# A change to a kernel

A Trainium2 kernel in raw Bass. Each change is traced through the code before it is run; then its result is given, and at the end why.

## The inputs

From the reference program:

~~~python
D_MODEL = 1024
BATCH = 1
SEQ = 256
DEPTH = 1
HEAD_DIM = 64
FOX_HEADS = 8
NSA_HEADS = 8
NSA_KV_HEADS = 2
CMP_BLOCK = 32
CMP_STRIDE = 16
CMP_HIDDEN = 256
SLC_BLOCK = 64
SLC_TOPK = 16
WINDOW = 512
Q_BLOCK = 128
N_GROUPS = 4
EXPERTS_PER_GROUP = 4
N_EXPERTS = N_GROUPS * EXPERTS_PER_GROUP
TOP_K_IN_GROUP = 2
D_EXPERT = 512
RMS_EPS = 1e-6
NEG_INF = -1e30
FORCE_SCORE = 1e4
FOX_W = FOX_HEADS * HEAD_DIM
NSA_W = NSA_HEADS * HEAD_DIM
NSA_KV_W = NSA_KV_HEADS * HEAD_DIM
IN_COLS = (FOX_W, FOX_W, FOX_W, FOX_HEADS,
           NSA_W, NSA_KV_W, NSA_KV_W, NSA_KV_W, NSA_KV_W, NSA_KV_W, NSA_KV_W, 3 * NSA_HEADS,
           D_MODEL, D_MODEL)
D_IN = sum(IN_COLS)
DEPTH_2 = 2
EXPAND = 2
MIX_WIDTH = EXPAND * D_MODEL
HG_WIDTH = MIX_WIDTH // 2
HG_HEAD_DIM = 128
HG_HEADS = HG_WIDTH // HG_HEAD_DIM
HG_CHUNK = 64
ATT_WIDTH = MIX_WIDTH - HG_WIDTH
ATT_HEAD_DIM = 64
ATT_HEADS = ATT_WIDTH // ATT_HEAD_DIM
ATT_KV_HEADS = max(1, ATT_HEADS // 8)
WINDOW_2 = 128
def setup_inputs(seed=0):
    out = dict(first_inputs(seed))
    for name, value in second_inputs(seed + 1).items():
        if name != "x":
            out[name + "_2"] = value
    return out
def setup_inputs(seed=0):
    import zlib
    import numpy as np
    out = dict(_drawn_inputs(seed))
    spreads = {}
    factors = {'norm_mix_g': 3.344,
     'fox_q_g': 8.0,
     'fox_k_g': 8.0,
     'nsa_q_g': 8.0,
     'nsa_k_g': 8.0,
     'cmp_k_pos': 3.819,
     'b_group': 22.898,
     'b_router': 30.946,
     'lb_param_2': 50.584,
     'sinks_2': 21.055,
     'cmp_v_pos': 5.132,
     'norm_ffn_g': 3.996,
     'g_pre_2': 4.814,
     'g_post_2': 7.105,
     'g_head_2': 7.11}
    for name, (base, spread) in spreads.items():
        noise = np.random.default_rng([zlib.crc32(name.encode()), seed]).standard_normal(out[name].shape)
        drawn = base * np.exp(spread * noise) if base else spread * noise
        out[name] = jnp.asarray(drawn.astype(out[name].dtype))
    for name, factor in factors.items():
        out[name] = (out[name] * factor).astype(out[name].dtype)
    return out
~~~

## The kernel

This version passes the check below. Parts that the changes do not touch are left out, as marked.

~~~python
from contextlib import ExitStack
import numpy as np
import concourse.bass as bass
from concourse import mybir
from concourse.alu_op_type import AluOpType as ALU
ACT = mybir.ActivationFunctionType
F32 = mybir.dt.float32
F32R = mybir.dt.float32r
U32 = mybir.dt.uint32
I32 = mybir.dt.int32
AX = mybir.AxisListType.X
P = 128
# ... lines 13 to 29 left out
PANEL = 4096
HALF = PANEL // 2
RING = 4
# ... lines 33 to 39 left out
N_PANELS = PN_L2 + LAYERS * L2_PANELS
Z5 = 288
PRM = {}
# ... lines 43 to 98 left out
class Piece:
    def __init__(self, number, load, part, cols, hi, lo, hi_count, lo_count, buf, free):
        self.number, self.load, self.part, self.cols = number, load, part, cols
        self.hi, self.lo, self.hi_count, self.lo_count = hi, lo, hi_count, lo_count
        self.buf, self.free = buf, free
def weight_pieces(halves):
    pieces, hi_n, lo_n = [], {"act": 0, "dve": 0}, {"dve": 0, "pool": 0}
    apart = {2 * (T_L2 + L2_TAKES * (l + 1)) - APART + i: PIECES + i for l in range(LAYERS) for i in range(APART)}
    used_by, turn = {}, 0
    for load, (_, cols, engines) in enumerate(halves):
        for part, (hi, lo) in enumerate(engines or ()):
            hi_n[hi] += 1
            lo_n[lo] += 1
            n = len(pieces)
            buf = apart.get(n, turn % PIECES)
            turn += n not in apart
            pieces.append(Piece(n, load, part, cols, hi, lo, hi_n[hi], lo_n[lo], buf, used_by.get(buf, -2) // 2 + 1))
            used_by[buf] = n
    assert len(pieces) == 2 * N_TAKES
    return pieces
def at_takes(table, jobs):
# ... lines 120 to 126 left out
    for take in table:
        def place(x):
            return order.index("turn_late" if x[0] == "turn" and x[1] in behind_weigh else x[0])
        mine = sorted((x for x in table[take] if x[0] in order), key=place)
        table[take] = [x for x in table[take] if x[0] not in order] + mine
def beside_block1():
# ... lines 133 to 142 left out
    table[30].insert(table[30].index(("compress", 2)), ("weigh_now", 7))
# ... lines 144 to 167 left out
    def wait_ge(self, sem, n):
        if n > self.seen.get(sem.name, 0):
            self.engine.wait_ge(sem, n)
            self.seen[sem.name] = n
# ... lines 172 to 183 left out
def build(nc, panels, x_in, prm_in, lay_in, pre_in, post_in, head_in, c1_in, c2_in, out):
    ctx = ExitStack()
    with ctx:
        V, A, T, G = nc.vector, nc.scalar, nc.tensor, nc.gpsimd
        pe, dve, act, pool, sp = Queue(T), Queue(V), Queue(A), Queue(G), Queue(nc.sync)
# ... lines 189 to 198 left out
        ring = sb("ring", RING * HALF)
# ... lines 200 to 242 left out
        def prmc(name, a=0, b=None):
            lo, hi = PRM[name]
            return prm[:, lo + a:(hi if b is None else lo + b)]
# ... lines 246 to 259 left out
        ntri = c1("ntri")
        fx, fsum = buf_b[:, 0:2 * P], buf_b[:, 2 * P:2 * P + S]
        cq = stat[:, 112:128].rearrange("p (a h) -> p a h", a=TT)
        ng = stat[:, 128:176].rearrange("p (a c h) -> p a c h", a=TT, c=3)
        kv2 = buf_c[:, 0:1024].rearrange("p (c g t) -> p c g t", c=2, g=2)
        blk = [buf_d[:, c * 1024:(c + 1) * 1024].rearrange("p (m g n) -> p m g n", m=16, g=2) for c in range(2)]
        kc_bd, vc_bd = buf_c[:, 1024:1088], buf_c[0:64, 1088:1216]
        Q, K, FG = gates[:, 0:2048], gates[:, 2048:4096], buf_d[:, :]
        level_mask = c2("level").bitcast(U32).rearrange("p (l t) -> p l t", l=LEVELS)
        def heads(c, n):
            return z3[:, :, c:c + n * HD].rearrange("p a (h d) -> p a h d", h=n)
        def operand(lo_col, n):
            return op_hi[:, lo_col:lo_col + n], op_lo[:, lo_col:lo_col + n]
        def sem(name):
            return ctx.enter_context(nc.semaphore(name))
        ld_first = sem("ld_first")
        ld_x, ld_x1, ld_prm, ld_c1, ld_lay, ld_c2, ld_pre, ld_post, st_out = (
            sem("ld_" + n) for n in ("x", "x1", "prm", "c1", "lay", "c2", "pre", "post", "out"))
        slot_ld = [sem(f"slot_ld{s}") for s in range(RING)]
        w_hi_done = {"act": sem("w_hi_act"), "dve": sem("w_hi_dve")}
        w_lo_done = {"dve": sem("w_lo_dve"), "pool": sem("w_lo_pool")}
        taken = sem("taken")
        tok_mm = sem("tok_mm")
        out_free = [sem("out_free0"), sem("out_free1")]
        dve_step, act_step, pool_step = sem("dve_step"), sem("act_step"), sem("pool_step")
        norm_sq, norm_ms, norm_rs, norm_x, norm_T, norm_hi, norm_lo = (
            sem("norm_" + n) for n in ("sq", "ms", "rs", "x", "T", "hi", "lo"))
        ffn_mm, ffn_sq, ffn_ms, ffn_rs, ffn_x, ffn_T, ffn_hi, ffn_lo = (
            sem("ffn_" + n) for n in ("mm", "sq", "ms", "rs", "x", "T", "hi", "lo"))
        x_new = sem("x_new")
        head_ms, head_rs, heads_done = sem("head_ms"), sem("head_rs"), sem("heads_done")
        side_T, side = sem("side_T"), sem("side")
        forget_x, forget_l, forget, forget_b = (sem("forget_" + n) for n in ("x", "l", "f", "b"))
        bound_x, bound_e, bounds = sem("bound_x"), sem("bound_e"), sem("bounds")
        route_w, route_hi, route_lo = sem("route_w"), sem("route_hi"), sem("route_lo")
        nsa_gate = sem("nsa_gate")
        gate_on, za_on = sem("gate_on"), sem("za_on")
        score_mm, score_in, score_max, score_p = (sem("score_" + n) for n in ("mm", "in", "max", "p"))
        turn_mm, turn_out, weighed = sem("turn_mm"), sem("turn_out"), sem("weighed")
        value_mm, value_out, value_hi = sem("value_mm"), sem("value_out"), sem("value_hi")
        cmp_mm, cmp_v, cmp_a, cmp_z, cmp_blk, cmp_ms, cmp_rs, cmp_n, cmp_s, cmp_f = (
            sem("cmp_" + n) for n in ("mm", "v", "a", "z", "blk", "ms", "rs", "n", "s", "f"))
        up_hi, up_lo, mix, mix_hi, mix_lo = (sem(n) for n in ("up_hi", "up_lo", "mix", "mix_hi", "mix_lo"))
        logit_mm, logit_T, route_mm, soft_in, soft_e, own, rank_mm, flagged, chosen, weights, sel_T, sel_out, row_mm, rows = (
            sem(n) for n in ("logit_mm", "logit_T", "route_mm", "soft_in", "soft_e", "own", "rank_mm", "flagged", "chosen", "weights",
                             "sel_T", "sel_out", "row_mm", "rows"))
        rs_hi, rs_lo, comb_mm, comb = sem("rs_hi"), sem("rs_lo"), sem("comb_mm"), sem("comb")
        xg_hi, xg_lo, gated, hidden, hid_T, hid_hi, hid_lo, group_out = (
            sem(n) for n in ("xg_hi", "xg_lo", "gated", "hidden", "hid_T", "hid_hi", "hid_lo", "group_out"))
        group_hi, back_mm = sem("group_hi"), sem("back_mm")
        f_ld, f_T, f_x, f_mm, f_gate, f_hid, f_turn, f_hidT, f_w, f_add = (
            sem("full_" + n) for n in ("ld", "T", "x", "mm", "gate", "hid", "turn", "hidT", "w", "add"))
        roped, swa_T, swa_q, swa_k = sem("roped"), sem("swa_T"), sem("swa_q"), sem("swa_k")
        qf_sig, qf_ready = sem("qf_sig"), sem("qf_ready")
        level_mm, level_qk, level_am, am_zero = sem("level_mm"), sem("level_qk"), sem("level_am"), sem("am_zero")
        cross_mm, upper, hg_mm, hg_out = sem("cross_mm"), sem("upper"), sem("hg_mm"), sem("hg_out")
        hg_ms, hg_rs, hg_done = (sem(n) for n in ("hg_ms", "hg_rs", "hg_done"))
        split_hi, split_lo = sem("split_hi"), sem("split_lo")
        back_T, back_hi, back_lo = sem("back_T"), sem("back_hi"), sem("back_lo")
        tail_mm, tail_sq, tail_y, tail_ms, tail_rs = (sem("tail_" + n) for n in ("mm", "sq", "y", "ms", "rs"))
        pre_sq, pre_ms, pre_rs, pre_x, pre_T, pre_hi, pre_lo = (
            sem("pre_" + n) for n in ("sq", "ms", "rs", "x", "T", "hi", "lo"))
        dv, ac, po = Steps(dve_step), Steps(act_step), Steps(pool_step)
        halves = weight_halves()
        pieces = weight_pieces(halves)
        beside = beside_block1()
        for l in range(LAYERS):
            beside.update(beside_layer(l))
        raw_at = [i for i, h in enumerate(halves) if h[2] is None]
        def hi_of(p):
            if p.buf >= PIECES:
                return w_apart[:, (p.buf - PIECES) * PIECE:(p.buf - PIECES + 1) * PIECE]
            return w_hi[:, p.buf * PIECE:p.buf * PIECE + p.cols]
        def lo_of(p):
            if p.buf >= PIECES:
                return w_apart[:, (p.buf - PIECES + APART) * PIECE:(p.buf - PIECES + APART + 1) * PIECE]
            return w_lo[:, p.buf * PIECE:p.buf * PIECE + p.cols]
        def raw_of(p):
            c = p.load % RING * HALF + p.part * PIECE
            return ring[:, c:c + p.cols]
# ... lines 340 to 346 stand in the diff
                return n
            l, r = divmod(t - T_L2, L2_TAKES)
            return min(n + min(APART, max(0, r - 56)), 2 * (T_L2 + L2_TAKES * (l + 1)) + 1)
        def tt(o, a, b, op):
            return V.tensor_tensor(o, a, b, op)
        def ts(o, a, s1, s2, op0, op1=None):
            return V.tensor_scalar(o, a, s1, s2, op0, op1) if op1 is not None else V.tensor_scalar(o, a, s1, None, op0)
        def rstd_in(o, ss, n):
            return V.tensor_scalar(o, ss, 1.0 / n, EPS, ALU.mult, ALU.add)
        def rstd_pow(o):
            e = minus_half[0:o.shape[0], 0:1]
            for _ in o.shape[2:]:
                e = e.unsqueeze(2)
            return G.tensor_tensor(o, o, e.to_broadcast(list(o.shape)), ALU.pow)
        def norm_at(a, k):
            b, n = (2 + k // 4, k % 4) if a else (4 + k // 2, k % 2)
            return ps[:, b, n * P:(n + 1) * P]
        def job_stats(job):
            b0 = 192 + 32 * (job % 2)
            mx, ng_, sm, ex, rec = (stat[:, b0 + 4 * i:b0 + 4 * i + 4] for i in range(5))
            return mx, ng_, sm, ex, rec
        def s_of(job):
            return s_buf[:, job % 2 * 768:(job % 2 + 1) * 768]
        def fox_rows(k):
            c = k % 2 * S
            return fox_hi[:, k * S:(k + 1) * S], fox_lo[k // 2][:, c:c + S]
        def att_rows(k, a):
            c = a * D + k * P
            return att_hi[:, c:c + P], att_lo[:, a, ZQA + k * P:ZQA + (k + 1) * P]
        def ends(job):
            return (job - L1_JOBS) % SWA_PAIRS - SWA_PAIRS + 2 if job >= L1_JOBS else -1
        def value_of(job):
            c = S if ends(job) == 1 else 0
            return ps[:, 6, c:c + S]
        def pt_of(job):
            return pt_buf[:, job % 2 * 768:(job % 2 + 1) * 768]
        def side_bank(n):
            return 3 if n == 1 else 7
        def feature_at(t0, t):
            return (t - t0) // 2 % 2, (t - t0) % 2
        place_r = [384]
        def small(n):
            place_r[0] += n
            return stat[:, place_r[0] - n:place_r[0]]
        def small3(n):
            return small(2 * n).rearrange("p (a n) -> p a n", a=TT)
        lg = small3(20)
        e16 = lg[:, :, 4:20].rearrange("p a (g j) -> p a g j", g=4)
        ge, gr, goh, gm, gi = small3(4), small(2), small3(4), small(2), small(2)
        goh2 = goh.rearrange("p a g -> p (a g)")
        rank, over, most, comb2 = small(8), small(4), small(1), small(32)
        wr3 = wr[:, :].rearrange("p (k n) -> p k n", k=KT)
        lg_T = buf_c[0:64, 0:TT * S]
        pg, ein, pe_, pr_, pn, oh1, m1, i1 = small(2), small3(4), small3(4), small(2), small3(4), small3(4), small(2), small(2)
        sel4 = small(32).rearrange("p (a g j) -> p a g j", a=TT, g=4)
        pn2, oh2, m2, i2, msum, smx = small3(4), small3(4), small(2), small(2), small(2), small(2)
        assert place_r[0] <= 704
        comb_g = stat[:, 704:768]
        first = c1("first").unsqueeze(1).to_broadcast([P, TT, 4])
        sel = sel_r[:, :].bitcast(F32)
        rows_in = gates[:, :]
        rin = rows_in.rearrange("p (g k n) -> p k g n", g=4, k=KT)
        sg, hid = buf_c[:, 1024:2048], buf_d[:, 0:1024]
        pick_hi, pick_lo = zin_r[:, 0:TT * D], zin_r[:, TT * D:2 * TT * D]
        full_x, full_w, full_g, full_hT = zin[:, 4096:5120], gates[:, :], buf_d[:, 1024:1536], buf_d[:, 1536:2048]
        full_h, full_c = buf_c[:, 0:512], zin[:, 6144:6176]
        full_order = [(e, m) for e in range(N_EXP) for m in range(3)]
        def lay_of(l, a, b):
            return lay[:, l * PL_W + a:l * PL_W + b]
        def q_of(j):
            return Q[:, j * 1024:(j + 1) * 1024]
        def k_of(j):
            return K[:, j * 1024:(j + 1) * 1024]
        def am_of(j):
            return buf_c[:, j * 1024:(j + 1) * 1024].rearrange("p (n t) -> p n t", n=8)
        def expert_take(r):
            for kind, starts in (("gate", GATE_AT), ("up", UP_AT), ("down", DOWN_AT)):
                for j, r0 in enumerate(starts):
                    if r0 <= r < r0 + 4:
                        return kind, j, r - r0
        def sp_program():
            sp.wait_ge(ld_first, 16)
# ... lines 429 to 443 stand in the diff
            for a in range(TT):
                sp.wait_ge(x_new, 14 + 2 * a)
                nc.sync.dma_start(out[0, a * P:(a + 1) * P, :], x3[:, a, :]).then_inc(st_out, 16)
            sp.wait_ge(st_out, 32)
        def pe_program():
            def mm3(o, l, r, start, stop):
                T.matmul(o, l[0], r[0], start=start, stop=False)
                T.matmul(o, l[0], r[1], start=False, stop=False)
                return T.matmul(o, l[1], r[0], start=False, stop=stop)
            def turn128(o, a, n=P):
                return T.transpose(o, a, ident[0:n, 0:n])
            def weights_of(t, h=1):
                two = pieces[2 * t:2 * t + 2]
                for p in two[:h + 1]:
                    pe.wait_ge(w_lo_done[p.lo], p.lo_count)
                return [(hi_of(p), lo_of(p)) for p in two]
            def norm_turns(a):
                for k in range(KT):
                    pe.wait_ge(norm_x, 2 * a + k // 4 + 1)
                    m = turn128(norm_at(a, k), scr[:, a * D + k * P:a * D + (k + 1) * P])
                    if k % 2 and (a == 0 or k % 4 == 3):
                        m.then_inc(norm_T, 1)
            def rows_ready(n, k, a):
                if n == 0:
                    pe.wait_ge(norm_lo, 8 * a + k + 1)
                else:
                    pe.wait_ge(pre_lo, 4 * (n - 2) + 2 * a + k // 4 + 1)
            def token_half(w, i, a, cols, per, n, uses):
                ks = 2 * per
                if i == 0:
                    pe.wait_ge(out_free[a], uses)
                for j in range(ks):
                    k = ks * i + j
                    rows_ready(n, k, a)
                    c = j % per * cols
                    m = mm3(ps[:, a, 0:cols], (hi3[:, k, a * P:(a + 1) * P], lo3[:, k, a * P:(a + 1) * P]),
                            tuple(x[:, c:c + cols] for x in w[j // per]), k == 0, k == KT - 1)
                if a == 0 and ks * (i + 1) == KT:
                    m.then_inc(tok_mm, 1)
                if a == 1:
                    m.then_inc(taken, 1)
            def token_take(t, i, cols, per, n, uses):
                w = weights_of(t)
                for a in range(TT):
                    token_half(w, i, a, cols, per, n, uses)
            def pre_turns(l, a):
                for c in range(2):
                    pe.wait_ge(pre_x, 4 * l + 2 * a + c + 1)
                    for i in range(4):
                        o = a * D + (4 * c + i) * P
                        m = turn128(ps[:, 4 + 2 * a + c, i * P:(i + 1) * P], scr[:, o:o + P])
                    m.then_inc(pre_T, 1)
            def first_panel(l, t0, uses):
                for i in range(4):
                    if i == 3 and l == 0:
                        pre_turns(l, 1)
                    token_half(weights_of(t0 + i), i, 0, PIECE, 1, 2 + l, uses)
                if l:
                    pre_turns(l, 1)
                for i in range(4):
                    token_half(weights_of(t0 + i), i, 1, PIECE, 1, 2 + l, uses)
            def last_takes(l, t0):
                def product(a, k, h):
                    w = weights_of(t0 + k - KT + 6, h)
                    pe.wait_ge(back_lo, 4 * l + k // 2 + 1)
                    return mm3(ps[:, 4 + 2 * a + h, :], (hi3[:, k, a * P:(a + 1) * P], lo3[:, k, a * P:(a + 1) * P]),
                               w[h], False, k == KT - 1)
                for h in range(2):
                    for k in range(KT - 6, KT):
                        m = product(0, k, h)
                    m.then_inc(tail_mm, 1)
                if l + 1 < LAYERS:
                    for k in range(KT - 6, KT - 1):
                        product(1, k, 0)
                        product(1, k, 1).then_inc(taken, 1)
                    pre_turns(l + 1, 0)
                    product(1, KT - 1, 0).then_inc(tail_mm, 1)
                    product(1, KT - 1, 1).then_inc(taken, 1)
                    return
                for h in range(2):
# ... lines 524 to 574 left out
            def scores(job):
# ... lines 576 to 580 left out
                elif job < L1_JOBS:
# ... lines 582 to 595 left out
                for a, lo, n in ((1, 0, S), (0, S, P)):
                    for e in range(2):
                        half = slice(e * HD, (e + 1) * HD)
                        m = T.matmul(ps[:, 2 + e, lo:lo + n], q(a)[half, :], k[half, 0:n], start=True, stop=plain)
                    if plain:
                        continue
                    for e in range(2):
                        half = slice(e * HD, (e + 1) * HD)
                        head = ident[half, e * HD + job:e * HD + job + 1].to_broadcast([HD, P])
                        m = T.matmul(ps[:, 2 + e, lo:lo + n], head, fsum[half, 0:n], start=False, stop=True)
# ... lines 606 to 613 left out
            def values(job):
# ... lines 615 to 618 left out
                elif job < L1_JOBS:
# ... lines 620 to 629 left out
            def compress(step):
# ... lines 631 to 638 left out
                elif step == 2:
                    return
                elif step < 5:
# ... lines 642 to 644 left out
                    for load in raw_at[2 * h:2 * h + 2]:
                        pe.wait_ge(*landed(load))
                        w1.append(ring[:, load % RING * HALF:(load % RING + 1) * HALF].rearrange("p (m n) -> p m n", m=8))
# ... lines 648 to 652 left out
                elif step == 5:
# ... lines 654 to 656 left out
                elif step == 6:
# ... lines 658 to 665 left out
                elif step == 7:
                    pe.wait_ge(cmp_n, 1)
                    m = turn128(ps[0:64, 7, 0:64], scr[0:64, 768:832], 64)
                elif step == 8:
# ... lines 670 to 674 left out
                elif step < 11:
# ... lines 676 to 686 left out
                m.then_inc(cmp_mm, 1)
# ... lines 688 to 977 left out
            for t in range(T_MOE, T_L2):
# ... lines 979 to 981 left out
                if t - T_MOE in SELECT_AT:
                    select_turns(SELECT_AT.index(t - T_MOE))
# ... lines 984 to 987 left out
            for l in range(LAYERS):
# ... lines 989 to 992 left out
                for t in range(t0 + 4, t0 + L_ATT):
# ... lines 994 to 996 left out
                    elif r < L_ZA:
                        token_take(t, r - L_KV, 256, 2, 2 + l, uses + 2)
                    elif r < L_IH:
# ... lines 1000 to 1014 left out
        def dve_program():
            fed = [0]
            def feed(n):
                for p in pieces[fed[0]:n]:
                    if p.hi == "dve":
                        dve.wait_ge(*landed(p.load, p.part))
                        dve.wait_ge(taken, p.free)
                        V.tensor_copy(hi_of(p), raw_of(p)).then_inc(w_hi_done["dve"], 1)
                    if p.lo == "dve":
                        dve.wait_ge(w_hi_done[p.hi], p.hi_count)
                        tt(lo_of(p), raw_of(p), hi_of(p).bitcast(F32), ALU.subtract).then_inc(w_lo_done["dve"], 1)
# ... lines 1026 to 1145 left out
            def scores_out(job):
# ... lines 1147 to 1152 left out
                if job < FOX_JOBS:
                    dve.wait_ge(side, 5)
                    for a, lo, n in ((1, 0, S), (0, S, P)):
                        for e in range(2):
                            c = slice(e * 384 + lo, e * 384 + lo + n)
                            i = V.scalar_tensor_tensor(sc[:, c], ps[:, 2 + e, lo:lo + n], cq[:, a, 2 * job + e:2 * job + e + 1],
                                                       c1("causal")[:, c], ALU.add, ALU.add)
                elif job < L1_JOBS:
# ... lines 1161 to 1180 left out
            def weigh(job):
# ... lines 1182 to 1195 left out
                for e in range(2):
                    for a, lo, n in ((0, S, P), (1, 0, S)):
                        c = slice(e * 384 + lo, e * 384 + lo + n)
                        m = ts(sc[:, c], sc[:, c], rec[:, 2 * a + e:2 * a + e + 1], None, ALU.mult)
                m.then_inc(weighed, 1)
            def values_out(job):
                o = value_of(job)
                dve.wait_ge(value_mm, job + (2 if ends(job) == 0 else 1))
                if job < FOX_JOBS:
                    hi, lo = fox_rows(job)
                    dve.wait_ge(value_hi, job + 1)
                    tt(lo, o, hi.bitcast(F32), ALU.subtract).then_inc(value_out, 1)
# ... lines 1208 to 1254 left out
            def compress(step):
                if step in (0, 1):
                    dve.wait_ge(cmp_mm, step + 1)
# ... lines 1258 to 1261 left out
                elif step == 2:
# ... lines 1263 to 1272 left out
                elif step == 5:
                    dve.wait_ge(cmp_mm, 5)
                    V.tensor_copy(scr[:, 512:768], ps[:, 7, 0:256]).then_inc(cmp_v, 1)
                elif step == 6:
                    kcn, sq, ss = scr[0:64, 768:832], scr[0:64, 832:896], stat[0:64, 288:289]
                    dve.wait_ge(cmp_mm, 6)
# ... lines 1279 to 1289 left out
                elif step == 7:
                    dve.wait_ge(cmp_mm, 7)
# ... lines 1292 to 1295 left out
                elif step == 8:
# ... lines 1297 to 1299 left out
                    dve.wait_ge(cmp_mm, 8)
# ... lines 1301 to 1305 left out
                elif step >= 11:
                    a = step - 11
                    dst = z3[:, a, ZNQ:ZNQ + 512]
                    dve.wait_ge(cmp_mm, step)
# ... lines 1310 to 1764 left out
        def act_program():
# ... lines 1766 to 1768 left out
            def feed(n):
                for p in pieces[fed[0]:n]:
                    if p.hi == "act":
                        act.wait_ge(*landed(p.load, p.part))
# ... lines 1773 to 1800 left out
            def scores_out(job):
# ... lines 1802 to 1804 left out
                for c, lo, n in ((2, 0, S), (3, 384, S), (0, S, P), (1, 640, P)):
                    i = A.activation(sc[:, lo:lo + n], sc[:, lo:lo + n], ACT.Exp, bias=ng_[:, c:c + 1],
# ... lines 1807 to 1852 left out
            def compress(step):
                if step == 4:
                    act.wait_ge(side, 9)
                    act.wait_ge(cmp_mm, step)
                    A.activation(scr[:, 0:256], ps[:, 7, 0:256], ACT.Gelu_apprx_tanh).then_inc(cmp_a, 1)
                elif step == 8:
                    act.wait_ge(cmp_s, 1)
                    A.activation(scr[:, 1024:1536], scr[:, 1024:1536], ACT.Exp).then_inc(cmp_a, 1)
                elif step in (9, 10):
                    a = step - 9
                    act.wait_ge(cmp_f, 1)
                    act.wait_ge(cmp_mm, step)
# ... lines 1865 to 1902 left out
            def expert_out(t):
# ... lines 1904 to 1921 left out
                if t - T_MOE in SELECT_AT:
                    n = SELECT_AT.index(t - T_MOE)
# ... lines 1924 to 1929 left out
            def full_pass():
                for a in range(TT):
# ... lines 1932 to 1935 left out
                    for n, (e, m) in enumerate(full_order):
                        o, n_e = a * len(full_order) + n, a * N_EXP + e
                        act.wait_ge(f_mm, o)
                        for h in range(2):
                            nc.scalar.dma_start(full_w[:, h * HALF:(h + 1) * HALF],
                                                panels[2 * (PN_MOE + 3 * e + m) + h]).then_inc(f_ld, 16)
# ... lines 1942 to 1945 left out
                        elif m == 1:
# ... lines 1947 to 2011 left out
            nc.scalar.dma_start(ring[:, 0:HALF // 2], panels[halves[0][0], :, 0:HALF // 2]).then_inc(ld_first, 16)
            nc.scalar.dma_start(ring[:, HALF // 2:HALF], panels[halves[0][0], :, HALF // 2:HALF]).then_inc(slot_ld[0], 16)
# ... lines 2014 to 2076 left out
            for l in range(LAYERS):
# ... lines 2078 to 2087 left out
                for t in range(t0, t0 + L2_TAKES - 3):
                    ahead(t)
                    r = t - t0
                    if r in (3, 7, 9, 37, 41):
                        c, n = {3: (ZQA, 512), 7: (ZQA + 512, 512), 9: (ZKA, 256), 37: (ZI, 512), 41: (ZI + 512, 512)}[r]
                        if r > 3:
                            act.wait_ge(tok_mm, tok + (7, 9, 37, 41).index(r) + 2)
# ... lines 2095 to 2097 left out
                    elif L_ZA <= r < L_QF and (r - L_ZA) % 2:
# ... lines 2099 to 2102 left out
                    elif L_QF <= r < L_IH and (r - L_QF) % 2:
# ... lines 2104 to 2108 left out
                    elif r in (45, 49):
# ... lines 2110 to 2130 left out
        def pool_program():
            fed = [0]
            def feed(n):
                for p in pieces[fed[0]:n]:
                    if p.lo == "pool":
                        pool.wait_ge(w_hi_done[p.hi], p.hi_count)
                        G.tensor_tensor(lo_of(p), raw_of(p), hi_of(p).bitcast(F32),
                                        ALU.subtract).then_inc(w_lo_done["pool"], 1)
# ... lines 2139 to 2272 left out
def lay_out(x):
# ... lines 2274 to 2300 left out
    for l in range(LAYERS):
# ... lines 2302 to 2306 left out
        kv = np.concatenate([ka, va], 1).reshape(KT, P, 256).transpose(1, 0, 2).reshape(P, HALF)
        pan += cols(qa) + [np.concatenate([kv, np.zeros((P, HALF), w2.dtype)], 1)]
# ... lines 2309 to 2312 left out
    panels = np.stack(pan)
    assert panels.shape[0] == N_PANELS
    panels = np.ascontiguousarray(panels.reshape(N_PANELS, P, 2, HALF).transpose(0, 2, 1, 3)).reshape(-1, P, HALF)
# ... lines 2316 to 2336 left out
    return {"panels": panels, "x": g["x"], "head": head, "prm": prm, "lay": lay, "pre": g["g_pre_2"], "post": g["g_post_2"]}
# ... lines 2338 to 2351 left out
~~~

## The check

Each version is built for the chip and then run in the instruction-level simulator with its race detector on. The run must end, and the outputs must be finite and agree with the reference within bounds. A version can fail by a data race, a semaphore race, a deadlock, NaN or inf, wrong values, a read of memory that it has not written, or a refusal by the build. The simulator fills memory that was never written with NaN and refuses most reads of bytes that still belong to an earlier tile.

## Change 1, to the kernel above

~~~diff
--- before.py
+++ after.py
@@ -340,7 +340,7 @@
         def landed(load, part=3):
             if load == 0 and part < 2:
                 return ld_first, 16
-            return slot_ld[load % RING], 16 * (load // RING + 1)
+            return slot_ld[load % RING], 32 * (load // RING + 1) - 16 * (load % RING == 0)
         def fed_at(t):
             n = 2 * t + AHEAD
             if t < T_L2:
@@ -429,15 +429,17 @@
             for load, (index, _, _) in enumerate(halves):
                 if load == 0:
                     continue
-                before = load - RING
-                if before in raw_at:
-                    sp.wait_ge(cmp_mm, 3 + raw_at.index(before) // 2)
-                elif before >= 0:
-                    for p in pieces:
-                        if p.load == before:
-                            sp.wait_ge(w_lo_done[p.lo], p.lo_count)
-                s = load % RING
-                nc.sync.dma_start(ring[:, s * HALF:(s + 1) * HALF], panels[index]).then_inc(slot_ld[s], 16)
+                before, s = load - RING, load % RING
+                for q in range(2):
+                    if before in raw_at:
+                        sp.wait_ge(cmp_mm, 3 + raw_at.index(before) // 2)
+                    elif before >= 0:
+                        for p in pieces:
+                            if p.load == before and (before == 0 or p.part // 2 == q):
+                                sp.wait_ge(w_lo_done[p.lo], p.lo_count)
+                    c = s * HALF + q * (HALF // 2)
+                    nc.sync.dma_start(ring[:, c:c + HALF // 2],
+                                      panels[index, :, q * (HALF // 2):(q + 1) * (HALF // 2)]).then_inc(slot_ld[s], 16)
                 if load == 1:
                     nc.sync.dma_start(x3[:, 1, :], x_in[0, P:S, :]).then_inc(ld_x1, 16)
                     nc.sync.dma_start(prm[:, :], prm_in).then_inc(ld_prm, 16)
~~~

### Trace

1. The hunks in order.
 - Hunk 1, `landed`: for every load except parts 0 and 1 of load 0, the target on `slot_ld[load % RING]` goes from `16 * (load // RING + 1)` to `32 * (load // RING + 1) - 16 * (load % RING == 0)`.
 - Hunk 2, `sp_program`: each [128, 2048] load into a ring slot becomes two [128, 1024] DMAs, q = 0 and q = 1. Each adds 16 to the same `slot_ld[s]`. Before each, SP waits on `cmp_mm` for a raw predecessor, or on `w_lo_done` for the predecessor's pieces with `p.part // 2 == q`, or for all its pieces if the predecessor is load 0.
 - The bytes touched are those of `ring`; no PSUM bank, new buffer or new semaphore is involved.

2. Totals on slot 0. Load 0 is issued by ACT: columns 0:1024 add 16 to `ld_first`, and columns 1024:2048 add 16 to `slot_ld[0]`. The SP loop skips load 0. Load 4 adds 32, giving 48; the formula gives 32*2 - 16 = 48. Load 8 gives 80; the formula gives 96 - 16 = 80. For load 0 itself, parts 2 and 3 wait for 32 - 16 = 16, which is right.

3. Totals on slots 1 to 3. Load 1 adds 32 and the formula gives 32 - 0. Load 5 gives 64 against 64. A middle load such as 42 is slot 2, 42 // 4 = 10, so the target is 352; the loads on that slot are 2, 6, ..., 42, eleven of them, 11*32 = 352. The last load follows the same arithmetic on whichever slot it falls. No target exceeds what is sent, so the counts produce no hang.

4. Can a wait pass on a partial mixture? Two DMAs in flight share one semaphore, and the Trainium skill's DMA page warns that engine completions of a later DMA can fill the count for an earlier one. For load 5 the target is 64: 32 from load 1 and 32 from the two halves of load 5. No wait asks for 48 on slot 1, so the order in which the halves finish is immaterial. The remaining danger is q = 0 of load 9 being in flight before both halves of load 5 have landed.

5. That danger is followed through the waits. Before q = 0 of load 9, SP runs `sp.wait_ge(w_lo_done[p.lo], p.lo_count)` for parts 0 and 1 of load 5. The lo subtraction of part 0 follows `wait_ge(w_hi_done[p.hi], p.hi_count)`. The hi copy of part 0 follows `wait_ge(*landed(p.load, p.part))`, whose target is the whole 64, both halves included. If `Queue.seen` drops that wait, the same engine has already met 64 on that semaphore. So `slot_ld[1]` stood at 64 before load 9 could add anything. A later wait for 64, made by the engine that handles part 2 or 3, is met by exactly loads 1 and 5, even while load 9's first half counts toward 96.

6. Load 0 is the exception to step 5. Its parts 0 and 1 wait only on `ld_first`, so their lo completion says nothing of `slot_ld[0]`. With only the part filter, load 4's q = 0 could supply the 16 that parts 2 and 3 await. The clause `before == 0 or p.part // 2 == q` makes q = 0 of load 4 wait for all pieces of load 0, and parts 2 and 3 waited for `slot_ld[0]` at 16. The mixture is thus excluded on slot 0 as well.

7. Does q = 0 overwrite bytes that a part 2 or 3 reader still needs? `raw_of` starts at `p.load % RING * HALF + p.part * PIECE`. The value of `PIECE` is in a line left out. However, `first_panel` passes it as `cols` for `ps[:, a, 0:cols]`, an fp32 output limited to one 2 KiB bank, so it is at most 512. If it is 512, parts 0 and 1 occupy 0:1024 and parts 2 and 3 occupy 1024:2048, exactly the DMA boundary. Load 0 already used this boundary: parts below 2 rely on `ld_first`, which covers `ring[:, 0:HALF // 2]`, and parts 2 and up rely only on the other DMA. A smaller `PIECE` would put part 2 inside the first DMA's bytes, for which `landed` gives part 2 no wait of its own, so 512 is the likely value. The write regions do not cross into live pieces.

8. Are both readers of each piece finished? The hi copy and the lo subtraction read the raw bytes. Lo waits for hi's completion, and SP waits for lo's completion increment. Counts on each lo engine follow piece order, in `for p in pieces[...]`. For part 2 and part 3, q = 1 makes the same waits before its own write. If a load had no pieces in the second half, q = 1 would find no wait, but SP has passed q = 0's waits, which by step 5 imply that the old second-half DMA landed. Write after write is ordered too.

9. Raw loads. Both q iterations wait on `cmp_mm` at `3 + raw_at.index(before) // 2`: 3 for the first pair, 4 for the second. PE waits `landed(load)` with part 3, the full total, before reading its pair, and `m.then_inc(cmp_mm, 1)` comes once for steps 0, 1, 3 and 4, since step 2 returns. Count 3 therefore covers the first pair's matmuls. It also implies that both halves of the raw load landed, which the semaphore argument needs here.

10. Loads 1 to 3 have negative `before`, so six DMAs go out with no wait into untouched slots. The following `if load == 1` DMAs remain behind them, outside the q loop, and run once.

11. Can the split hang? q = 1 of load n needs parts 2 and 3 of load n - 4, earlier pieces whose own landing needs only load n - 4. q = 0 needs less than the old single load did, except at load 4, where it needs the same. No new cycle arises.

12. Operand legality. `panels[index, :, 0:1024]` has the form ACT already uses for load 0, and both sides are [128, 1024] of equal dtype with 128 partitions outermost, far below 65,535 descriptors per engine. Column offsets are multiples of 1024 elements, hence aligned. The source halves land at the matching ring columns, so values are unchanged.

13. Any direct use of `slot_ld` in lines left out cannot be judged; the printed waits all go through `landed`.

14. Weighing. No fault was found. The riskiest access is the early q = 0 refill while parts 2 and 3 of the old load are still being read and their waits may still be pending. Bytes are kept apart by the 1024-column boundary; counts are kept apart by the full-load target in `landed` and, for load 0, by `before == 0`. The forecast is that the version passes.

Verdict before the run: it passes the check (chance of passing: 90 in 100).

### Result

The version passed the check. It also gave the right result on a Trainium2 chip.

## Why change 1 passed

A near version failed with a semaphore race:

~~~text
SemaphoreRace: SP (I-98) increments semaphore 110:slot_ld0 from 16 to 32 and is not ordered after Activation (I-12309)'s wait for it >= 16, which can be met by Activation (I-12294) (incremented it to 16) and also by this update: on hardware the wait may pass after either.
~~~

From that version to this one:

~~~diff
--- before.py
+++ after.py
@@ -436,5 +436,5 @@
                     elif before >= 0:
                         for p in pieces:
-                            if p.load == before and p.part // 2 == q:
+                            if p.load == before and (before == 0 or p.part // 2 == q):
                                 sp.wait_ge(w_lo_done[p.lo], p.lo_count)
                     c = s * HALF + q * (HALF // 2)
~~~

The easiest place to break is slot 0. Load 0 is split over two semaphores: `landed` sends its parts 0 and 1 to `ld_first` and its later parts to `slot_ld[0]` at 16. The lo results of parts 0 and 1 therefore prove nothing about `slot_ld[0]`.

The near version filtered with `p.part // 2 == q` alone, so load 4's first half waited only for those parts. In its message, SP (I-98) raises slot_ld0 from 16 to 32. It is not ordered after Activation (I-12309)'s wait for 16, which I-12294 was meant to meet. I-98 is likely load 4's q = 0 DMA, and I-12294 ACT's DMA for the second half of load 0.

The clause `before == 0 or p.part // 2 == q` makes SP wait for the lo completion of every piece of load 0. That follows the hi copies, which follow the wait for 16.

Other slots need no such clause. Any piece's hi copy waits for the full total, 64 for load 5, so SP adds load 9's first 16 only after both halves of load 5 have landed. For raw predecessors `cmp_mm` plays that part. The rule about one wait met by different increments comes from the message; the Trainium skill's DMA page gives the same hazard for DMAs sharing a semaphore.

The trace in hindsight. The forecast was right, and step 6 decided it: it named the early refill by load 4 and the clause that stops it, which the near run confirms. Steps 2 to 5 recount correctly: 48, 80, 64, and 352 from eleven loads.

Step 10 is false in "six DMAs go out with no wait": `sp.wait_ge(ld_first, 16)` stands ahead of the loop, though no slot wait applies. Its next sentence is loose too: the `if load == 1` DMAs follow only load 1's two halves and are issued before those of loads 2 and 3. Step 11 is false in "except at load 4": with a raw predecessor, q = 0 also needs the same `cmp_mm` count as the old single load.

Step 7 inferred `PIECE` = 512 from its printed uses, since its definition is left out, and step 13 left unseen uses of `slot_ld` open. The pass shows no fault from either, without printing the value.

To carry over. When a ring load is split into DMAs that share one semaphore and the refill waits are split too, check that the first refill's remaining wait still proves the slot semaphore reached its full old total. Check separately any first load whose parts signal on different semaphores.
